# A change to a kernel

A Trainium2 kernel in raw Bass. Each change is traced through the code before it is run; then its result is given, and at the end why.

## The inputs

From the reference program:

~~~python
D_MODEL = 1024
BATCH = 1
SEQ = 1024
DEPTH = 1
DEC_BATCH = 8
DEC_SEQ = 8
PAST_LEN = 1024
PAGE_SIZE = 128
MIX_WIDTH = D_MODEL
LRU_WIDTH = MIX_WIDTH // 2
LRU_BLOCKS = 8
LRU_BLOCK = LRU_WIDTH // LRU_BLOCKS
CONV_WIDTH = 4
LRU_C = 8.0
ATTN_HEADS = 8
HEAD_DIM = (MIX_WIDTH - LRU_WIDTH) // ATTN_HEADS
KV_HEADS = 2
GROUP = ATTN_HEADS // KV_HEADS
WINDOW = 128
ROPE_THETA = 10000.0
N_MEM = 256
X_HEADS = 4
X_HEAD_DIM = D_MODEL // X_HEADS
D_FF = 2816
EPS = 1e-6
Q_WIDTH = ATTN_HEADS * HEAD_DIM
KV_WIDTH = KV_HEADS * HEAD_DIM
IN_COLS = 2 * LRU_WIDTH + Q_WIDTH + 2 * KV_WIDTH
kernel_name = 'hymba_rglru_swa_macaron_memxattn_step'
~~~

The reference program's inputs, by name, type and shape:

~~~text
x_prompt: float32 [1, 1024, 1024]
x_sample: float32 [8, 8, 1024]
mem_prompt: float32 [1, 256, 1024]
cache_mem_k: float32 [1, 8, 256, 4, 256]
cache_mem_v: float32 [1, 8, 256, 4, 256]
cache_swa_k: float32 [1, 8, 128, 2, 64]
cache_swa_v: float32 [1, 8, 128, 2, 64]
state_conv: float32 [1, 8, 3, 512]
state_lru_h: float32 [1, 8, 512]
g_ffn1: float32 [1, 1024]
w1_gate: float32 [1, 1024, 2816]
w1_up: float32 [1, 1024, 2816]
w1_down: float32 [1, 2816, 1024]
g_mix: float32 [1, 1024]
w_in: float32 [1, 1024, 1792]
conv_w: float32 [1, 4, 512]
conv_b: float32 [1, 512]
w_a: float32 [1, 8, 64, 64]
b_a: float32 [1, 512]
w_i: float32 [1, 8, 64, 64]
b_i: float32 [1, 512]
lam: float32 [1, 512]
sink: float32 [1, 8]
g_lru_out: float32 [1, 512]
g_attn_out: float32 [1, 512]
w_out: float32 [1, 1024, 1024]
g_xattn: float32 [1, 1024]
g_mem: float32 [1, 1024]
w_cq: float32 [1, 1024, 1024]
w_ck: float32 [1, 1024, 1024]
w_cv: float32 [1, 1024, 1024]
w_co: float32 [1, 1024, 1024]
g_ffn2: float32 [1, 1024]
w2_gate: float32 [1, 1024, 2816]
w2_up: float32 [1, 1024, 2816]
w2_down: float32 [1, 2816, 1024]
g_final: float32 [1024]
~~~

## The kernel

This version passes the check below. Parts that the changes do not touch are left out, as marked.

~~~python
from contextlib import ExitStack
import numpy as np
import concourse.bass as bass
from concourse import mybir
F32 = mybir.dt.float32
F32R = mybir.dt.float32r
ALU = mybir.AluOpType
ACT = mybir.ActivationFunctionType
AX_X = mybir.AxisListType.X
P = 128
D = 1024
KT = D // P
SEQ = 1024
NS, LS = 8, 8
TS = NS * LS
T = TS + SEQ
# ... lines 17 to 23 left out
WIN = 128
NB = SEQ // WIN
KVH = 2
GRP = NH // KVH
NM = 256
# ... lines 29 to 31 left out
IN_T = (2 * LRU + NH * HD + 2 * KVH * HD) // P
NEG = -1.0e30
CH = [(0, 364), (364, 362), (726, 362)]
NC = len(CH)
M_U, M_G, M_Q, M_K, M_V = 0, 4, 8, 12, 13
DOWN_BANKS = (6, 7, 0, 3, 1, 4, 2, 5)
COLS = {}
_n = 0
for _name, _w in [("g_ffn1", KT), ("g_mix", KT), ("g_xattn", KT), ("g_ffn2", KT), ("g_mem", KT), ("g_final", KT),
                  ("g_lru_out", LT), ("g_attn_out", LT), ("conv_w", 4 * LT), ("conv_b", LT), ("b_a", LT),
                  ("b_i", LT), ("lam", LT), ("sink", NH), ("sink_s", 4), ("h0", LT * NS), ("hist", LT * NS * 3)]:
    COLS[_name] = (_n, _w)
    _n += _w
NCST = _n
# ... lines 46 to 52 stand in the diff
SUM0 = {k: sum(1 if j == "mem" else NC for j in NORMS[:n]) for n, k in enumerate(NORMS)}
SPLIT0 = {k: n * NC * KT for n, k in enumerate(("ffn1", "mix", "cat", "xattn", "co", "ffn2"))}
def groups_before(pair):
    return max(base + (min(pair, b) - a) * each for a, b, base, each in GROUPS if pair > a) if pair else 0
class Steps:
    def __init__(self, eng, sem, base=0):
        self.eng, self.sem, self.base, self.n = eng, sem, base, 0
    def mark(self, ins):
        self.n += 1
        ins.then_inc(self.sem, 1)
        return self.base + self.n
    def done(self, ins):
        self.eng.wait_ge(self.sem, self.mark(ins))
def build(nc, t_in, t_out):
    ctx = ExitStack()
    with ctx:
        def sem(name):
            return ctx.enter_context(nc.semaphore(name))
        START = 16512
        LIMIT = 229344
        def at(name, shape, off, dt=F32):
            size = 4 * int(np.prod(shape[1:]))
            assert off % 32 == 0 and off + size <= LIMIT, (name, off, size)
            return nc.alloc_sbuf_tensor_at(name, shape, dt, offset=off)
        ROW = 4 * T
        X0 = START
        A0 = X0 + KT * ROW
        RS0 = A0 + 2 * KT * ROW
        W0 = RS0 + ROW
        C0 = W0 + 6 * 4096
        P0 = C0 + 928 + 512 + 576
        x = at("x", [P, KT, T], X0)
        act_hi = at("act_hi", [P, KT, T], A0, F32R)
# ... lines 86 to 93 stand in the diff
        small = at("small", [P, NSM], C0 + 1440)
        ACC0 = P0 + 68608
        lrup = at("lrup", [P, 8, LT], ACC0 + 2 * ROW)
        acc = at("acc", [P, T], ACC0)
        sq = at("sq", [P, T], ACC0 + ROW)
        ff_raw_up = at("ff_raw_up", [P, KT, P], P0)
        ff_raw_down = at("ff_raw_down", [P, KT, P], P0 + 4096)
# ... lines 101 to 108 left out
        mix = at("mix", [P, IN_T, T], P0)
# ... lines 110 to 112 left out
        bd = at("bd", [P, LT, 2, P], P0 + M_V * ROW)
        mem_kT = at("mem_kT", [P, KT, NM], P0 + M_G * ROW)
        mem_v = at("mem_v", [P, 2, D], P0 + M_G * ROW + 8192)
        mem_raw = at("mem_raw", [P, KT, NM], P0 + M_G * ROW + 8192)
        cur = [A0]
        def here(name, shape, dt=F32):
            tns = at(name, shape, cur[0], dt)
            cur[0] += -(-4 * int(np.prod(shape[1:])) // 32) * 32
            assert cur[0] <= RS0, name
            return tns
        rope_cos = here("rope_cos", [P, T])
        rope_sin = here("rope_sin", [P, T])
        masks = here("masks", [P, 2, 2 * WIN])
# ... lines 126 to 131 left out
        v_b = here("v_b", [P, WIN])
        v_n = [here(f"v_n{s}", [P, KVH * HD]) for s in range(2)]
        rot_q = here("rot_q", [P, GRP, WIN])
        rot_k = here("rot_k", [P, WIN])
        st8 = here("st8", [P, 8, NH])
        memn_hi = here("memn_hi", [P, KT, NM], F32R)
        memn_lo = here("memn_lo", [P, KT, NM], F32R)
# ... lines 139 to 163 left out
        ps = ctx.enter_context(nc.psum_tensor("ps", [P, 8, 512], F32))
# ... lines 165 to 167 left out
        def cd(name, j):
            return cst[:, bass.ds(j + COLS[name][0], 1)]
# ... lines 170 to 186 left out
        w_split = [sem(f"w_split{s}") for s in range(2)]
        w_mm = [sem(f"w_mm{s}") for s in range(2)]
# ... lines 189 to 203 left out
        lru_normed = sem("lru_normed")
        swa_tab = sem("swa_tab")
        rope_tab = sem("rope_tab")
        rot_mm, rope_done = sem("rot_mm"), sem("rope_done")
        sc_mm, sc_taken, nmax_done, exp_done, p_done = (
            sem("sc_mm"), sem("sc_taken"), sem("nmax_done"), sem("exp_done"), sem("p_done"))
        pt_mm, pt_ev = sem("pt_mm"), sem("pt_ev")
# ... lines 211 to 216 stand in the diff
        s_rot_mm, s_rope, s_sc_mm, s_nmax, s_exp, s_p = (
            sem("s_rot_mm"), sem("s_rope"), sem("s_sc_mm"), sem("s_nmax"), sem("s_exp"), sem("s_p"))
        s_pt_mm, s_pt_ev, s_pv_mm, s_o_ev = sem("s_pt_mm"), sem("s_pt_ev"), sem("s_pv_mm"), sem("s_o_ev")
        x_tab = sem("x_tab")
        ckv_in = [sem(f"ckv_in{s}") for s in range(2)]
        xq_st, x_sc_mm, x_nmax, x_exp, x_p = sem("xq_st"), sem("x_sc_mm"), sem("x_nmax"), sem("x_exp"), sem("x_p")
        x_pt_mm, x_pt_ev, x_pv_mm, x_o_ev, x_own = (
# ... lines 224 to 230 left out
        def _(sp):
            def load_gu(f, w, t, first=False):
                if not first:
# ... lines 234 to 236 left out
            def load_down(f, w, j, first=False):
                if not first:
# ... lines 239 to 241 left out
            def load_ffn(f, w):
                load_gu(f, w, 1)
                load_down(f, w, 0, first=True)
                load_gu(f, w, 2)
                load_gu(f, w, 3)
                with sp.Fori(1, FI - 1) as i:
# ... lines 248 to 251 left out
            def load_pairs(a, b):
                with sp.Fori(a, b) as p:
                    for s in range(2):
                        sp.wait_ge(w_split[s], p)
# ... lines 256 to 258 left out
            for c, (o, n) in enumerate(CH):
                sp.dma_start(x[:, :, o:o + n], t_in["x"][:, :, o:o + n]).then_inc(x_in[c], 16)
                if c == 0:
                    load_gu(f, t_in["w_ffn1"], 0, first=True)
# ... lines 263 to 269 left out
            load_pairs(1, PAIR_KV + 1)
            sp.wait_ge(w_mm[1], groups_before(PAIR_KV))
            for dst, src in ((rotm, "rotm"), (rope_cos, "cos"), (rope_sin, "sin"), (ident, "ident")):
                sp.dma_start(dst[:, :], t_in[src]).then_inc(rope_tab, 16)
            sp.dma_start(masks[:, :, :], t_in["masks"]).then_inc(swa_tab, 16)
# ... lines 275 to 280 left out
            load_pairs(PAIR_KV + 1, PAIR_CO)
            sp.wait_ge(w_mm[1], groups_before(PAIR_CO))
# ... lines 283 to 289 left out
            with sp.Fori(1, NS // 2) as i:
# ... lines 291 to 293 left out
            load_pairs(PAIR_CO + 1, PAIRS)
            f = ffn["ffn2"]
            sp.wait_ge(act_lo_done, SPLIT0["co"] + NC * KT)
            sp.wait_ge(w_split[0], PAIRS)
            sp.wait_ge(w_split[1], PAIRS)
            load_gu(f, t_in["w_ffn2"], 0, first=True)
            load_ffn(f, t_in["w_ffn2"])
        @block.gpsimd
        def _(pool):
            def split(raw, hi, lo, steps, last=None):
                one = ones[:, :].unsqueeze(1).to_broadcast([P, KT, P])
                steps.done(pool.tensor_tensor(hi[:, :, :], raw[:, :, :], one, ALU.mult))
                ins = pool.tensor_tensor(lo[:, :, :], raw[:, :, :], hi[:, :, :].bitcast(F32), ALU.subtract)
                steps.done(ins) if last is None else ins.then_inc(last, 1)
            def split_gu(f, t, s):
                pool.wait_ge(f["gu_in"], (t + 1) * 32)
                steps = Steps(pool, f["pool_own"], t * 3)
                split(w_raw[0], w_hi[s], w_lo[s], steps)
                split(ff_raw_up, up_hi[s], up_lo[s], steps, f["gu_split"])
            def split_down(f, j):
                pool.wait_ge(f["dn_in"], (j + 1) * 32)
                steps = Steps(pool, f["pool_dn"], j * 3)
                split(w_raw[1], dn_hi[0], dn_lo[0], steps)
                split(ff_raw_down, dn_hi[1], dn_lo[1], steps, f["dn_split"])
            def split_ffn(f):
# ... lines 319 to 323 left out
                with pool.Fori(1, FI - 1) as i:
# ... lines 325 to 332 left out
            def split_plain(s, p):
                pool.wait_ge(w_in[s], (p + 1) * 16)
                split(w_raw[s], w_hi[s], w_lo[s], Steps(pool, w_pool, p * 2 + s), w_split[s])
            f = ffn["ffn1"]
            pool.wait_ge(ones_set, 1)
            split_gu(f, 0, 0)
            split_ffn(f)
# ... lines 340 to 350 stand in the diff
            split_gu(f, 0, 0)
            pool.wait_ge(w_mm[1], groups_before(PAIRS))
            split_ffn(f)
        @block.tensor
        def _(pe):
            def three(out, pairs, first, last):
                ins = None
                for n, (wh, wl, ah, al) in enumerate(pairs):
                    end = last and n == len(pairs) - 1
                    pe.matmul(out, wh, ah, start=(first and n == 0), stop=False)
                    pe.matmul(out, wh, al, start=False, stop=False)
                    ins = pe.matmul(out, wl, ah, start=False, stop=end)
                return ins
            def product(out, wh, wl, c, feed):
                o, n = CH[c]
                for k in range(KT):
                    if feed:
                        pe.wait_ge(act_lo_done, SPLIT0[feed] + c * KT + k + 1)
                    ins = three(out, [(wh[:, k, :], wl[:, k, :], act_hi[:, k, o:o + n], act_lo[:, k, o:o + n])],
                                k == 0, k == KT - 1)
                return ins
# ... lines 372 to 378 left out
            def gu(f, t, s, feed=None, taken=None, norm=None):
                pe.wait_ge(f["gu_split"], t + 1)
                for c, (o, n) in enumerate(CH):
                    if taken:
                        taken(c)
                    product(ps[:, c, 0:n], w_hi[s], w_lo[s], c, feed).then_inc(f["gate_mm"], 1)
# ... lines 385 to 387 left out
            def down(f, j, t_before):
                pe.wait_ge(f["dn_split"], j + 1)
                for n_ in range(KT * NC):
# ... lines 391 to 398 left out
                    three(ps[:, bank, 0:n], [(dn_hi[s][:, m, :], dn_lo[s][:, m, :], hid_hi[s][:, o:o + n],
                                              hid_lo[s][:, o:o + n]) for s in range(2)], True, True)\
                        .then_inc(f["dn_mm"], 1)
            def ffn_layer(f, key, before):
# ... lines 403 to 415 left out
                with pe.Fori(1, FI) as i:
# ... lines 417 to 420 left out
            def tile(stage, p, s, n0, feed=None, norm=None):
                pe.wait_ge(w_split[s], p + 1)
                for c, (o, n) in enumerate(CH):
                    pe.wait_ge(g_ev[stage], n0 + c + 1)
                    ins = product(ps[:, 3 * s + c, 0:n], w_hi[s], w_lo[s], c, feed)
                    ins.then_inc(w_mm[s], 1)
                    if norm and c == 1:
                        sum_squares(norm, CH, KT)
            def plain(stage, pair0, pairs, feed, norm=None):
                tile(stage, pair0, 0, 0, feed=feed, norm=norm)
                tile(stage, pair0, 1, NC)
                with pe.Fori(1, pairs) as i:
                    for s in range(2):
                        tile(stage, i + pair0, s, i * (2 * NC) + s * NC)
            pe.wait_ge(ones_set, 1)
            ffn_layer(ffn["ffn1"], "ffn1", lambda: None)
            def lru_gates(ct):
                pe.wait_ge(conv_back, ct + 1)
                if ct == 0:
                    pe.wait_ge(bd_in, 16)
                    pe.wait_ge(ssq_ev, SUM0["mix"] + NC)
                for j in range(2 * NC):
# ... lines 443 to 446 left out
                    pe.matmul(ps[:, 6 + n_ % 2, 0:n], bd[:, ct, j // NC, :], mix[:, M_U + ct, o:o + n],
                              start=True, stop=True).then_inc(lru_mm, 1)
            plain("in", PAIR_IN, 4, "mix", norm="mix")
# ... lines 450 to 453 left out
            pe.wait_ge(lru_ev, LT * 2 * NC)
            sum_squares("lru", CH, LT)
            pe.wait_ge(ssq_ev, SUM0["lru"] + NC)
            sum_squares("mem", [(0, NM)], 1)
            pe.wait_ge(ssq_ev, SUM0["mem"] + 1)
            pe.wait_ge(g_ev["in"], 6 + 3 * IN_T)
            pe.wait_ge(rope_tab, 64)
# ... lines 461 to 472 stand in the diff
                pe.wait_ge(rope_done, b + 1)
                pe.wait_ge(sc_taken, b + 1)
                for h in range(NH):
                    kv, g = divmod(h, GRP)
                    r = slice(kv * HD, kv * HD + HD)
                    for half in range(2):
                        k = k_r[1 - s] if half == 0 else k_r[s]
                        ins = pe.matmul(ps[:, h // 2, (h % 2) * 256 + half * WIN:(h % 2) * 256 + half * WIN + WIN],
# ... lines 481 to 487 stand in the diff
                pe.wait_ge(pt_ev, b * 2 + kv + 1)
                for g in range(GRP):
                    for half in range(2):
                        ins = pe.transpose(ps[:, 4 + half, g * WIN:(g + 1) * WIN],
# ... lines 492 to 548 stand in the diff
            pe.matmul(ps[:, 6, 256:256 + TS], rotm[:, :], mix[:, M_K, 0:TS], start=True, stop=True)\
              .then_inc(s_rot_mm, 1)
            pe.wait_ge(pt_ev, NB * 2 + 1)
            for b in range(NS):
                pe.transpose(ps[0:LS, 4 + b // 4, (b % 4) * P:(b % 4 + 1) * P], mix[:, M_V, b * LS:(b + 1) * LS],
                             ident[:, :]).then_inc(s_rot_mm, 1)
            pe.wait_ge(s_rope, 1)
            pe.wait_ge(sc_taken, NB + 1)
            for b in range(NS):
                for kv in range(KVH):
                    r = slice(kv * HD, kv * HD + HD)
                    q = qs_r[r, b, :, :]
                    out = ps[32 * (b % 4):32 * (b % 4) + 32, (b // 4) * 2 + kv, 0:WIN + LS]
                    pe.matmul(out[:, 0:WIN], q, kc_T[r, b, :], start=True, stop=True)
                    ins = pe.matmul(out[:, WIN:WIN + LS], q, ks_r[r, b * LS:(b + 1) * LS], start=True, stop=True)
            ins.then_inc(s_sc_mm, 1)
            pe.wait_ge(s_p, 1)
            for t in range(4):
                pe.transpose(ps[:, 2, t * P:(t + 1) * P], ss_m[:, t, 0:WIN], ident[:, :])
                ins = pe.transpose(ps[0:LS, 3, t * P:(t + 1) * P], ss_m[:, t, WIN:WIN + LS], ident[:, :])
            ins.then_inc(s_pt_mm, 1)
            pe.wait_ge(s_pt_ev, 3)
            for b in range(NS):
                for kv in range(KVH):
                    t, j = (b // 4) * 2 + kv, b % 4
                    r = slice(kv * HD, kv * HD + HD)
                    out = ps[r, 6, b * 32:(b + 1) * 32]
                    pe.matmul(out, v_c[:, b, r], pcs_T[:, t, 32 * j:32 * j + 32], start=True, stop=False)
                    ins = pe.matmul(out, vs_n[:, b, r], pns_T[:, t, 32 * j:32 * j + 32], start=False, stop=True)
            ins.then_inc(s_pv_mm, 1)
            sum_squares("attn", CH, LT)
            plain("out", PAIR_OUT, 4, "cat")
# ... lines 581 to 583 left out
            def x_scores(b, half, s):
                pe.wait_ge(xq_st, b + 1)
                pe.wait_ge(x_exp, b + 1)
                for h in range(XH):
                    for d in range(2):
                        pe.matmul(ps[:, h // 2, (h % 2) * NM:(h % 2 + 1) * NM], xq_b[:, 2 * h + d, :],
                                  mem_kT[:, 2 * h + d, :], start=(d == 0), stop=(d == 1))
                pe.wait_ge(ckv_in[s], half * 32 + 32)
                for h in range(XH):
                    for d in range(2):
                        ins = pe.matmul(ps[32 * h:32 * h + 32, 2, 0:NM], qs_b[:, 2 * h + d, :],
                                        ck_T[s][:, 2 * h + d, :], start=(d == 0), stop=(d == 1))
                ins.then_inc(x_sc_mm, 1)
            def x_turn(b, s):
# ... lines 598 to 600 left out
                for h in range(XH):
                    for mt in range(2):
                        pe.transpose(ps[:, 3 + mt, h * P:(h + 1) * P], xs_m[s][:, h, mt * P:(mt + 1) * P],
                                     x_id[:, :])
                for mt in range(2):
                    ins = pe.transpose(ps[:, 5, mt * P:(mt + 1) * P], ys_m[s][:, mt * P:(mt + 1) * P], x_id[:, :])
                ins.then_inc(x_pt_mm, 1)
            def x_weigh(b, s):
                pe.wait_ge(x_pt_ev, b + 2)
                for kt in range(KT):
                    for mt in range(2):
                        pe.matmul(ps[:, 6 + kt // 4, (kt % 4) * P:(kt % 4 + 1) * P],
                                  mem_v[:, mt, kt * P:(kt + 1) * P], xp_T[:, mt, kt // 2, :],
                                  start=(mt == 0), stop=(mt == 1))
                for kt in range(KT):
                    for mt in range(2):
                        h = kt // 2
                        ins = pe.matmul(ps[:, 5, 256 + kt * LS:256 + (kt + 1) * LS],
                                        cv_n[s][:, mt, kt * P:(kt + 1) * P], yp_T[:, mt, 32 * h:32 * h + LS],
                                        start=(mt == 0), stop=(mt == 1))
                ins.then_inc(x_pv_mm, 1)
            def x_step(b, half, s, more=True):
                if more:
# ... lines 624 to 627 left out
            with pe.Fori(0, NB // 2 - 1) as i:
                x_step(i * 2, i, 0)
                x_step(i * 2 + 1, i, 1)
            x_step(NB - 2, NB // 2 - 1, 0)
            x_step(NB - 1, NB // 2 - 1, 1, more=False)
# ... lines 633 to 636 left out
        def _(act):
            def squares(key, tiles, src, ready):
                for m in range(tiles):
                    square(key, m, src(m), ready)
            def square(key, m, src, ready):
                ready(m)
                if not (isinstance(m, int) and m == 0):
                    act.wait_ge(sq_used, m + SQ0[key])
                act.activation(sq[:, :], src, ACT.Square).then_inc(sq_done, 1)
# ... lines 646 to 648 left out
            def hi_parts(key, src, gain=None, ready=None):
                for c, (o, n) in enumerate(CH):
                    if ready:
                        ready(c)
                    for k in range(KT):
                        act.activation(act_hi[:, k, o:o + n], src(k)[:, o:o + n], ACT.Copy,
# ... lines 655 to 664 left out
            def ffn_layer(f, after):
                ffn_tile(f, 0, 0, None)
                ffn_tile(f, 1, 1, None)
                with act.Fori(1, FI) as i:
# ... lines 669 to 680 left out
            ffn_layer(ffn["ffn1"], "mix")
            hi_parts("mix", x_tile, "g_mix")
            rms("mix", T)
            for ct in range(LT):
                act.wait_ge(conv_done, ct + 1)
                act.activation(mix[:, M_U + ct, :], t_conv[:, :], ACT.Copy).then_inc(conv_back, 1)
            act.wait_ge(g_ev["in"], 6 + 8 * NC)
            act.activation(mix[:, M_G:M_G + LT, :], mix[:, M_G:M_G + LT, :], ACT.Gelu_apprx_tanh)\
# ... lines 689 to 709 left out
            squares("lru", LT, lambda m: mix[:, M_U + m, :], lambda m: None)
# ... lines 711 to 715 left out
            act.activation(memn_hi[:, :, :], mem_raw[:, :, :], ACT.Copy).then_inc(memn_hi_done, 1)
# ... lines 717 to 722 left out
            def take_v(b, s):
                act.wait_ge(vt_mm, b + 1)
                act.activation(v_n[s][:, :], ps[:, 7, WIN:2 * WIN], ACT.Copy).then_inc(vt_ev, 1)
            def block_step(b, s, more=True):
                for kv in range(KVH):
                    act.wait_ge(pt_mm, b * 2 + kv + 1)
                    act.activation(p_T[:, :, kv * GRP:(kv + 1) * GRP, :], ps[:, 4:6, :], ACT.Copy)\
                       .then_inc(pt_ev, 1)
                if more:
                    exps(b + 1, 1 - s)
                    take_v(b + 1, 1 - s)
            act.sem_inc(pt_ev, 1)
            exps(0, 0)
            take_v(0, 0)
            with act.Fori(0, NB // 2 - 1) as i:
                block_step(i * 2, 0)
                block_step(i * 2 + 1, 1)
            block_step(NB - 2, 0)
            act.wait_ge(rope_done, NB)
            act.wait_ge(vt_ev, NB)
            act.dma_start(t_out["k_prompt"], k_r[1][:, :]).then_inc(stored, 16)
            act.dma_start(t_out["v_prompt"], v_n[1][:, :]).then_inc(stored, 16)
            block_step(NB - 1, 1, more=False)
# ... lines 746 to 770 left out
            act.dma_start(t_out["mem_k"], mem_kT[:, :, :]).then_inc(stored, 16)
            act.dma_start(t_out["mem_v"], mem_v[:, :, :]).then_inc(stored, 16)
# ... lines 773 to 780 left out
            act.wait_ge(w_mm[1], groups_before(PAIR_CQ))
# ... lines 782 to 804 left out
            act.wait_ge(x_pv_mm, NB)
            act.wait_ge(x_o_ev, 1 + NB)
            hi_parts("co", lambda k: xq[:, k, :])
            plain_squares("co", "ffn2")
            act.wait_ge(w_mm[1], groups_before(PAIRS))
# ... lines 810 to 819 left out
        def _(dve):
            own = Steps(dve, dve_own)
            def take_out(out, src):
                return dve.tensor_scalar(out, src, 1.0, None, ALU.mult)
            def add_square(key, m):
                dve.wait_ge(sq_done, m + (SQ0[key] + 1))
                if isinstance(m, int) and m == 0:
# ... lines 827 to 839 left out
            def lo_parts(key, src, gain=None):
                for c, (o, n) in enumerate(CH):
                    for k in range(KT):
                        dve.wait_ge(act_hi_done, SPLIT0[key] + c * KT + k + 1)
                        hi = act_hi[:, k, o:o + n].bitcast(F32)
                        if gain:
                            ins = dve.scalar_tensor_tensor(out=act_lo[:, k, o:o + n], in0=src(k)[:, o:o + n],
                                                           scalar=c_(gain, k), in1=hi, op0=ALU.mult,
                                                           op1=ALU.subtract)
                        else:
                            ins = dve.tensor_tensor(act_lo[:, k, o:o + n], src(k)[:, o:o + n], hi, ALU.subtract)
                        ins.then_inc(act_lo_done, 1)
# ... lines 852 to 883 left out
            def ffn_layer(f, key, after):
# ... lines 885 to 889 left out
                with dve.Fori(1, FI) as i:
# ... lines 891 to 906 left out
            def scaled_take(stage, s, p, dst):
                for c, (o, n) in enumerate(CH):
                    dve.wait_ge(w_mm[s], slot_groups(stage, p, c))
                    dve.tensor_tensor(dst[:, o:o + n], ps[:, 3 * s + c, 0:n], rstd[:, o:o + n], ALU.mult)\
                       .then_inc(g_ev[stage], 1)
            def slot_groups(stage, p, c):
                a, _, base, each = GROUPS[0] if stage == "in" else GROUPS[2]
                return p * each + (base - a * each + c + 1)
# ... lines 915 to 939 left out
            ffn_layer(ffn["ffn1"], "ffn1", "mix")
            lo_parts("mix", x_tile, "g_mix")
            dve.sem_inc(g_ev["in"], 6)
            inverse_rms("mix", D)
            def take_in(a, b):
                with dve.Fori(a, b) as p:
                    for s in range(2):
                        scaled_take("in", s, p, mix[:, bass.ds(p * 2 + s, 1), :].squeeze(1))
            take_in(0, 2)
            own.base, own.n = own.base + own.n, 0
            dve.wait_ge(g_ev["in"], 6 + 4 * NC)
            for ct in range(LT):
                u = mix[:, M_U + ct, :]
# ... lines 953 to 963 left out
                for d in (1, 2, 3):
# ... lines 965 to 967 left out
                    for n_, (to, src) in enumerate(parts):
                        ins = dve.scalar_tensor_tensor(out=to, in0=src, scalar=w, in1=to, op0=ALU.mult, op1=ALU.add)
                        if d == 3 and n_ == 2:
                            ins.then_inc(conv_done, 1)
                        else:
                            own.done(ins)
            take_in(2, 4)
            def lru_tile(ct):
                u, g = mix[:, M_U + ct, :], mix[:, M_G + ct, :]
# ... lines 977 to 1000 left out
            for m in range(8, IN_T):
                if m < 8 + LT:
                    lru_tile(m - 8)
                scaled_take("in", m % 2, m // 2, mix[:, m, :])
            def norm_tiles(first, gain, before):
                for ct in range(LT):
                    tile_ = mix[:, first + ct, :]
# ... lines 1008 to 1022 left out
            dve.tensor_tensor(memn_lo[:, :, :], mem_raw[:, :, :], memn_hi[:, :, :].bitcast(F32), ALU.subtract)\
               .then_inc(memn_lo_done, 1)
            dve.memset(k_r[1][:, :], 0.0)
            own.done(dve.memset(v_n[1][:, :], 0.0))
            own.done(dve.tensor_scalar(st8[:, 7, :], c_("sink", 0, NH), HD ** 0.5, None, ALU.mult))
            dve.sem_inc(sc_taken, 1)
            dve.sem_inc(o_ev, 1)
            dve.sem_inc(kv_ev, 1)
            dve.wait_ge(rope_tab, 64)
            def blk(b):
# ... lines 1033 to 1094 stand in the diff
            dve.tensor_tensor(rot_q[:, :, 0:TS], ps[:, 6, 0:256].rearrange("p (g w) -> p g w", g=GRP),
                              over(sin, GRP, TS), ALU.mult)
            dve.tensor_tensor(rot_k[:, 0:TS], ps[:, 6, 256:256 + TS], sin, ALU.mult)
            dve.tensor_tensor(q_r[:, :, 0:TS], mix[:, M_Q:M_Q + GRP, 0:TS], over(cos, GRP, TS), ALU.mult)
            own.done(dve.tensor_tensor(ks_r[:, :], mix[:, M_K, 0:TS], cos, ALU.mult))
            dve.tensor_tensor(qs_r[:, :, :, :].rearrange("p b g t -> p g b t"),
                              q_r[:, :, 0:TS].rearrange("p g (b t) -> p g b t", b=NS),
                              rot_q[:, :, 0:TS].rearrange("p g (b t) -> p g b t", b=NS), ALU.add)
            dve.tensor_tensor(ks_r[:, :], ks_r[:, :], rot_k[:, 0:TS], ALU.add).then_inc(s_rope, 1)
# ... lines 1104 to 1117 left out
            dve.tensor_copy(mix[:, M_Q:M_Q + GRP, 0:TS].rearrange("p g (b t) -> p g b t", b=NS),
# ... lines 1119 to 1124 left out
            def cat_tile(k):
                return mix[:, M_U + k, :] if k < LT else mix[:, M_Q + k - LT, :]
            lo_parts("cat", cat_tile)
            def plain_residual(stage, pair0, key):
                def take(m, p, s):
                    to = x[:, m, :] if isinstance(m, int) else x[:, bass.ds(m, 1), :].squeeze(1)
                    for c, (o, n) in enumerate(CH):
                        dve.wait_ge(w_mm[s], slot_groups(stage, p, c))
                        dve.tensor_tensor(to[:, o:o + n], ps[:, 3 * s + c, 0:n], to[:, o:o + n], ALU.add)\
# ... lines 1134 to 1136 left out
                for s in range(2):
                    take(s, pair0, s)
                with dve.Fori(1, KT // 2) as i:
                    for s in range(2):
                        take(i * 2 + s, i + pair0, s)
                dve.wait_ge(g_ev[stage], 6 + NC * KT)
            plain_residual("out", PAIR_OUT, "xattn")
# ... lines 1144 to 1146 left out
            with dve.Fori(0, KT // 2) as i:
                for s in range(2):
                    scaled_take("cq", s, i + PAIR_CQ, xq[:, bass.ds(i * 2 + s, 1), :].squeeze(1))
            dve.wait_ge(g_ev["cq"], 6 + NC * KT)
            def xcol(b):
                return bass.ds(b * P + TS, P)
            def x_stage(b):
                dve.tensor_copy(qs_b[:, :, :], xq[:, :, bass.ds(b * LS, 32)])
                dve.tensor_copy(xq_b[:, :, :], xq[:, :, xcol(b)]).then_inc(xq_st, 1)
            def x_soft(b, s, steps):
                dve.wait_ge(x_sc_mm, b + 1)
                steps.mark(dve.tensor_reduce(xst[:, s, 0, :], ps[:, 0:2, :].rearrange("p a (h w) -> p (a h) w", w=NM),
                                             AX_X, ALU.max))
                steps.done(dve.tensor_reduce(yst[:, 4 * s:4 * s + 1], ps[:, 2, 0:NM], AX_X, ALU.max))
# ... lines 1161 to 1163 left out
            def x_norm(b, s, steps):
                dve.wait_ge(x_exp, b + 2)
                steps.mark(dve.reciprocal(xst[:, s, 3, :], xst[:, s, 2, :]))
                steps.done(dve.reciprocal(yst[:, 4 * s + 3:4 * s + 4], yst[:, 4 * s + 2:4 * s + 3]))
# ... lines 1168 to 1171 left out
            X_STEPS = 4
            def x_take(b):
                dve.wait_ge(x_pv_mm, b + 1)
                take_out(xq[:, :, xcol(b)], ps[:, 6:8, :].rearrange("p a (k w) -> p (a k) w", w=P))
                dve.tensor_copy(xq[:, :, bass.ds(b * LS, LS)],
                                ps[:, 5, 256:256 + TS].rearrange("p (k w) -> p k w", w=LS)).then_inc(x_o_ev, 1)
            def x_step(b, s, more=True, stage=True):
                if more:
                    steps = Steps(dve, x_own, (b + 1) * X_STEPS)
                    x_soft(b + 1, 1 - s, steps)
                    if stage:
                        x_stage(b + 2)
                    x_norm(b + 1, 1 - s, steps)
# ... lines 1185 to 1187 left out
            first = Steps(dve, x_own, 0)
            x_soft(0, 0, first)
            x_stage(1)
            x_norm(0, 0, first)
            with dve.Fori(0, NB // 2 - 1) as i:
                x_step(i * 2, 0)
                x_step(i * 2 + 1, 1)
            x_step(NB - 2, 0, stage=False)
            x_step(NB - 1, 1, more=False)
            dve.wait_ge(x_o_ev, 1 + NB)
# ... lines 1198 to 1205 left out
_OUTS = {
    "y": (P, KT, T), "mem_k": (P, KT, NM), "mem_v": (P, 2, D), "k_prompt": (P, WIN), "v_prompt": (P, KVH * HD),
    "k_sample": (P, NS, WIN), "v_sample": (WIN, NS, KVH * HD), "small": (P, NSM),
}
def tables():
    half = HD // 2
    inv = (10000.0 ** (-np.arange(half) / half)).astype(np.float32)
    pos = np.concatenate([np.tile(1024 + np.arange(LS), NS), np.arange(SEQ)]).astype(np.float32)
    ang = np.tile(inv, P // half)[:, None] * pos[None, :]
    rot = np.zeros((P, P), np.float32)
    for m in range(P):
        if m % HD < half:
            rot[m + half, m] = -1.0
        else:
            rot[m - half, m] = 1.0
    i, j = np.arange(WIN)[:, None], np.arange(2 * WIN)[None, :]
    band = np.where((j > i) & (j <= i + WIN), 0.0, NEG).astype(np.float32)
    start = np.where(j >= WIN, band, np.float32(NEG))
    masks = np.stack([start, band], axis=1)
    tok, key = (np.arange(P) % LS)[:, None], np.arange(WIN + LS)[None, :]
    mask_s = np.where((key > tok) & (key <= tok + WIN), 0.0, NEG).astype(np.float32)
    return {"cos": np.cos(ang).astype(np.float32), "sin": np.sin(ang).astype(np.float32), "rotm": rot,
            "ident": np.eye(P, dtype=np.float32), "masks": np.ascontiguousarray(masks), "mask_s": mask_s}
def kernel(**inputs):
    import concourse.bacc as bacc
    from concourse.bass_utils import run_bass_kernel_spmd
    a = {k: np.asarray(v) for k, v in inputs.items()}
    def per_tile(v):
        return v.reshape(-1, P).T
    def lhs_tiles(w):
        k, m = w.shape
        return w.reshape(k // P, P, m // P, P).transpose(2, 1, 0, 3)
    heads = [kv * GRP + g for g in range(GRP) for kv in range(KVH)]
    perm = np.concatenate([np.arange(h * HD, (h + 1) * HD) for h in heads])
    w_in = a["w_in"][0]
# ... lines 1241 to 1247 stand in the diff
    def ffn_weights(n):
        return np.stack([lhs_tiles(a[f"w{n}_gate"][0]), lhs_tiles(a[f"w{n}_up"][0]),
                         a[f"w{n}_down"][0].reshape(FT, P, KT, P)], axis=1)
    tokens = np.concatenate([a["x_sample"].reshape(TS, D), a["x_prompt"][0]])
    def feature_major(v):
        return v.T.reshape(-1, P, v.shape[0]).transpose(1, 0, 2)
    bd = np.zeros((P, LT, 2, P), np.float32)
    nb = LRU // 8
    for g in range(8):
        r = slice((g % 2) * nb, (g % 2 + 1) * nb)
# ... lines 1258 to 1260 left out
    sink_s = np.tile(np.repeat(sink.reshape(KVH, GRP).T, LS, axis=0), (4, 2))
    parts = {
# ... lines 1263 to 1266 left out
        "conv_w": np.concatenate([per_tile(a["conv_w"][0, j]) for j in range(4)], axis=1),
        "sink": np.tile(sink, (P, 1)),
        "sink_s": sink_s,
        "h0": a["state_lru_h"][0].T.reshape(LT, P, NS).transpose(1, 0, 2).reshape(P, LT * NS),
        "hist": a["state_conv"][0].transpose(2, 0, 1).reshape(LT, P, NS, 3).transpose(1, 0, 2, 3)
        .reshape(P, LT * NS * 3),
    }
    host = {
        "x": feature_major(tokens),
        "cst": np.concatenate([parts[k] for k in COLS], axis=1),
        "w_ffn1": ffn_weights(1), "w_ffn2": ffn_weights(2), "w_plain": plain, "bd": bd,
        "mem": feature_major(a["mem_prompt"][0]),
        "kc": a["cache_swa_k"][0].transpose(2, 3, 0, 1).reshape(P, NS, WIN),
        "vc": a["cache_swa_v"][0].transpose(1, 0, 2, 3).reshape(WIN, NS, KVH * HD),
        "ck": a["cache_mem_k"][0].reshape(NS, NM, KT, P).transpose(0, 3, 2, 1),
        "cv": a["cache_mem_v"][0].reshape(NS, 2, P, D).transpose(0, 2, 1, 3),
        **tables(),
    }
    host = {k: np.ascontiguousarray(v) for k, v in host.items()}
# ... lines 1286 to 1291 left out
    y = o["y"].transpose(2, 1, 0).reshape(T, D)
    small = o["small"]
    conv_p = small[:, SM_CP:SM_CS].reshape(P, LT, 3).transpose(2, 1, 0).reshape(1, 1, 3, LRU)
    conv_s = small[:, SM_CS:SM_HP].reshape(P, LT, NS, 3).transpose(2, 3, 1, 0).reshape(1, NS, 3, LRU)
    h_p = small[:, SM_HP:SM_HS].T.reshape(1, 1, LRU)
    h_s = small[:, SM_HS:].reshape(P, LT, NS).transpose(2, 1, 0).reshape(1, NS, LRU)
    return (
        y[TS:].reshape(1, SEQ, D), y[:TS].reshape(NS, LS, D),
        o["mem_k"].transpose(2, 1, 0).reshape(1, 1, NM, XH, XD),
        o["mem_v"].transpose(1, 0, 2).reshape(1, 1, NM, XH, XD),
        o["k_prompt"].T.reshape(1, 1, WIN, KVH, HD), o["v_prompt"].reshape(1, 1, WIN, KVH, HD),
        conv_p, h_p,
        o["k_sample"].transpose(1, 2, 0).reshape(1, NS, WIN, KVH, HD),
        o["v_sample"].transpose(1, 0, 2).reshape(1, NS, WIN, KVH, HD),
        conv_s, h_s,
    )
~~~

## The check

Each version is built for the chip and then run in the instruction-level simulator with its race detector on. The run must end, and the outputs must be finite and agree with the reference within bounds. A version can fail by a data race, a semaphore race, a deadlock, NaN or inf, wrong values, a read of memory that it has not written, or a refusal by the build. The simulator fills memory that was never written with NaN and refuses most reads of bytes that still belong to an earlier tile.

## Change 1, to the kernel above

~~~diff
--- before.py
+++ after.py
@@ -46,7 +46,7 @@
 SM_CP, SM_CS, SM_HP, SM_HS = 0, LT * 3, LT * 3 + LT * NS * 3, LT * 3 + LT * NS * 3 + LT
 NSM = SM_HS + LT * NS
 PAIR_IN, PAIR_KV, PAIR_OUT, PAIR_CQ, PAIR_CO, PAIRS = 0, 7, 15, 19, 23, 27
-GROUPS = [(PAIR_IN, PAIR_KV, 0, NC), (PAIR_KV, PAIR_OUT, 7 * NC, 1), (PAIR_OUT, PAIRS, 7 * NC + 8, NC)]
+GROUPS = [(PAIR_IN, PAIR_KV, 0, NC), (PAIR_KV, PAIR_OUT, 7 * NC, 0), (PAIR_OUT, PAIRS, 7 * NC, NC)]
 NORMS = ("ffn1", "mix", "lru", "mem", "attn", "xattn", "ffn2", "final")
 _TILES = {"lru": LT, "mem": 1, "attn": LT}
 SQ0 = {k: sum(_TILES.get(j, KT) for j in NORMS[:n]) for n, k in enumerate(NORMS)}
@@ -86,8 +86,10 @@
         act_lo = at("act_lo", [P, KT, T], A0 + KT * ROW, F32R)
         rstd = at("rstd", [P, T], RS0)
         w_raw = [at(f"w_raw{s}", [P, KT, P], W0 + s * 4096) for s in range(2)]
-        w_hi = [at(f"w_hi{s}", [P, KT, P], W0 + 8192 + s * 4096, F32R) for s in range(2)]
-        w_lo = [at(f"w_lo{s}", [P, KT, P], W0 + 16384 + s * 4096, F32R) for s in range(2)]
+        w_hi2 = at("w_hi2", [P, 2, KT, P], W0 + 8192, F32R)
+        w_lo2 = at("w_lo2", [P, 2, KT, P], W0 + 16384, F32R)
+        w_hi = [w_hi2[:, s, :, :] for s in range(2)]
+        w_lo = [w_lo2[:, s, :, :] for s in range(2)]
         assert NCST * 4 <= 928 and NSM * 4 <= 576
         cst = at("cst", [P, NCST], C0)
         ones = at("ones", [P, P], C0 + 928)
@@ -211,6 +213,7 @@
         vt_mm, vt_ev = sem("vt_mm"), sem("vt_ev")
         pv_mm, o_ev = sem("pv_mm"), sem("o_ev")
         kv_ev = sem("kv_ev")
+        rot_ev, v_st, mem_mm = sem("rot_ev"), sem("v_st"), sem("mem_mm")
         swa_own = sem("swa_own")
         mem_in = sem("mem_in")
         kvc_in = sem("kvc_in")
@@ -340,11 +343,26 @@
             for s in range(2):
                 pool.wait_ge(f["up_mm"], (FT - 1 + s) * NC)
                 split_plain(s, 0)
-            for pair0, pair1, base, each in GROUPS:
-                with pool.Fori(max(pair0, 1), pair1) as p:
+            def split_pairs(first, last, pair0, base):
+                with pool.Fori(first, last) as p:
                     for s in range(2):
-                        pool.wait_ge(w_mm[s], p * each + (base - pair0 * each))
+                        pool.wait_ge(w_mm[s], p * NC + (base - pair0 * NC))
                         split_plain(s, p)
+            split_pairs(1, PAIR_KV + 1, PAIR_IN, 0)
+            for s in range(2):
+                pool.wait_ge(mem_mm, 1 + s)
+                split_plain(s, PAIR_KV + 1)
+            with pool.Fori(1, NB // 2) as i:
+                for s in range(2):
+                    pool.wait_ge(mem_mm, i * 4)
+                    split_plain(s, i * 2 + PAIR_KV)
+                for s in range(2):
+                    pool.wait_ge(mem_mm, i * 4 + (1 + s))
+                    split_plain(s, i * 2 + (PAIR_KV + 1))
+            for s in range(2):
+                pool.wait_ge(mem_mm, 2 * NB)
+                split_plain(s, PAIR_OUT)
+            split_pairs(PAIR_OUT + 1, PAIRS, PAIR_OUT, 7 * NC)
             f = ffn["ffn2"]
             pool.wait_ge(w_mm[0], groups_before(PAIRS))
             pool.wait_ge(stored, 16 * 9)
@@ -461,12 +479,13 @@
             def blk(b):
                 return bass.ds(b * WIN + TS, WIN)
             def rotate(b):
-                if not isinstance(b, int) or b > 0:
-                    pe.wait_ge(o_ev, b)
+                if not (isinstance(b, int) and b == 0):
+                    pe.wait_ge(rot_ev, b)
+                if not isinstance(b, int) or b > 1:
+                    pe.wait_ge(o_ev, b - 1)
+                    pe.wait_ge(vt_ev, b - 1)
+                    pe.wait_ge(kv_ev, b * 2 - 3)
                 pe.matmul(ps[:, 6, :], rotm[:, :], mix[:, M_Q:M_Q + GRP, blk(b)], start=True, stop=True)
-                if not isinstance(b, int) or b > 0:
-                    pe.wait_ge(vt_ev, b)
-                    pe.wait_ge(kv_ev, b * 2 - 1)
                 pe.matmul(ps[:, 7, 0:WIN], rotm[:, :], mix[:, M_K, blk(b)], start=True, stop=True)\
                   .then_inc(rot_mm, 1)
             def scores(b, s):
@@ -481,7 +500,7 @@
                                         q_r[r, g, :], k[r, :], start=True, stop=True)
                 ins.then_inc(sc_mm, 1)
             def turn_v(b):
-                pe.wait_ge(rope_done, b + 1)
+                pe.wait_ge(v_st, b + 1)
                 pe.wait_ge(kv_ev, b * 2 + 1)
                 pe.transpose(ps[:, 7, WIN:2 * WIN], v_b[:, :], ident[:, :]).then_inc(vt_mm, 1)
             def turn_p(b, s, kv):
@@ -492,57 +511,56 @@
                                            s_m[s][:, kv * GRP + g, half * WIN:(half + 1) * WIN], ident[:, :])
                 ins.then_inc(pt_mm, 1)
             def weigh(b, s, kv):
+                pe.wait_ge(pt_ev, b * 2 + kv + 2)
                 for half in range(2):
                     v = v_n[1 - s] if half == 0 else v_n[s]
                     ins = pe.matmul(ps[kv * HD:(kv + 1) * HD, 6, :], v[:, kv * HD:(kv + 1) * HD],
                                     p_T[:, half, kv * GRP:(kv + 1) * GRP, :], start=(half == 0), stop=(half == 1))
                 return ins
-            def memory_tile(b, s):
-                pe.wait_ge(w_split[s], b + (PAIR_KV + 1))
-                pe.wait_ge(kv_ev, b * 2 + s + 1)
-                if s == 0:
-                    pe.wait_ge(vt_ev, b + 1)
-                for mt in range(1 if s == 0 else 2):
-                    for k in range(KT):
-                        if s == 0:
-                            out = ps[:, 7, 256:512]
-                            ins = three(out, [(w_hi[0][:, k, :], w_lo[0][:, k, :], memn_hi[:, k, :],
-                                               memn_lo[:, k, :])], k == 0, k == KT - 1)
-                        else:
-                            r = slice(mt * P, (mt + 1) * P)
-                            out = ps[:, 7, 256 + mt * P:256 + (mt + 1) * P]
-                            ins = three(out, [(memn_hi[:, k, r], memn_lo[:, k, r], w_hi[1][:, k, :],
-                                               w_lo[1][:, k, :])], k == 0, k == KT - 1)
-                ins.then_inc(w_mm[s], 1)
-            def block_step(b, s, more=True):
+            def memory_tile(b, s, j):
+                for slot in ((j,) if s == 0 else (0, 1)):
+                    pe.wait_ge(w_split[slot], b + (PAIR_KV + 1))
+                pe.wait_ge(kv_ev, b * 2 + j + 1)
+                out = ps[:, 7, 256:512]
+                for k in range(KT):
+                    if s == 0:
+                        ins = three(out, [(w_hi[j][:, k, :], w_lo[j][:, k, :], memn_hi[:, k, :],
+                                           memn_lo[:, k, :])], k == 0, k == KT - 1)
+                    else:
+                        r = slice(j * P, (j + 1) * P)
+                        ins = three(out, [(memn_hi[:, k, r], memn_lo[:, k, r], w_hi2[:, :, k, :],
+                                           w_lo2[:, :, k, :])], k == 0, k == KT - 1)
+                ins.then_inc(mem_mm, 1)
+            def block_step(b, s, more=True, rot=True):
                 if more:
-                    rotate(b + 1)
+                    scores(b + 1, 1 - s)
                 pe.wait_ge(p_done, b + 1)
                 turn_p(b, s, 0)
-                if more:
-                    pe.wait_ge(rope_done, b + 2)
-                memory_tile(b, 0)
+                if rot:
+                    rotate(b + 2)
                 turn_p(b, s, 1)
-                if more:
-                    scores(b + 1, 1 - s)
-                if not more:
+                pe.wait_ge(vt_ev, b + 1)
+                if rot:
+                    pe.wait_ge(rot_ev, b + 3)
+                else:
                     pe.wait_ge(o_ev, b + 1)
-                pe.wait_ge(pt_ev, b * 2 + 2)
+                memory_tile(b, s, 0)
                 weigh(b, s, 0)
-                memory_tile(b, 1)
-                pe.wait_ge(pt_ev, b * 2 + 3)
+                memory_tile(b, s, 1)
                 weigh(b, s, 1).then_inc(pv_mm, 1)
                 if more:
                     turn_v(b + 1)
             rotate(0)
             scores(0, 0)
+            rotate(1)
+            pe.wait_ge(rot_ev, 2)
             turn_v(0)
             pe.wait_ge(memn_lo_done, 1)
             with pe.Fori(0, NB // 2 - 1) as i:
                 block_step(i * 2, 0)
                 block_step(i * 2 + 1, 1)
-            block_step(NB - 2, 0)
-            block_step(NB - 1, 1, more=False)
+            block_step(NB - 2, 0, rot=False)
+            block_step(NB - 1, 1, more=False, rot=False)
             pe.wait_ge(kvc_in, 48)
             pe.wait_ge(o_ev, NB + 1)
             pe.matmul(ps[:, 6, 0:GRP * TS], rotm[:, :], mix[:, M_Q:M_Q + GRP, 0:TS], start=True, stop=True)
@@ -1033,62 +1051,81 @@
                 return bass.ds(b * WIN + TS, WIN)
             def over(ap, n, w):
                 return ap.unsqueeze(1).to_broadcast([P, n, w])
-            SWA_STEPS = 13
-            def rope(b, s, steps):
-                cos, sin = rope_cos[:, blk(b)], rope_sin[:, blk(b)]
+            def rope_read(b):
+                sin = rope_sin[:, blk(b)]
                 dve.wait_ge(rot_mm, b + 1)
-                if not (isinstance(b, int) and b == 0):
-                    dve.wait_ge(sc_mm, b)
-                    dve.wait_ge(vt_mm, b)
                 dve.tensor_tensor(rot_q[:, :, :], ps[:, 6, :].rearrange("p (g w) -> p g w", g=GRP),
                                   over(sin, GRP, WIN), ALU.mult)
-                steps.mark(dve.tensor_tensor(rot_k[:, :], ps[:, 7, 0:WIN], sin, ALU.mult))
+                dve.tensor_tensor(rot_k[:, :], ps[:, 7, 0:WIN], sin, ALU.mult).then_inc(rot_ev, 1)
+            def rope(b, s, steps):
+                cos = rope_cos[:, blk(b)]
                 dve.tensor_tensor(q_r[:, :, :], mix[:, M_Q:M_Q + GRP, blk(b)], over(cos, GRP, WIN), ALU.mult)
-                dve.tensor_copy(v_b[:, :], mix[:, M_V, blk(b)])
                 steps.done(dve.tensor_tensor(k_r[s][:, :], mix[:, M_K, blk(b)], cos, ALU.mult))
+                dve.wait_ge(rot_ev, b + 1)
                 dve.tensor_tensor(q_r[:, :, :], q_r[:, :, :], rot_q[:, :, :], ALU.add)
                 dve.tensor_tensor(k_r[s][:, :], k_r[s][:, :], rot_k[:, :], ALU.add).then_inc(rope_done, 1)
-            def softmax(b, s, steps, mask):
+            def add_mask(b, s, mask):
                 dve.wait_ge(sc_mm, b + 1)
                 dve.tensor_tensor(s_m[s][:, :, :], ps[:, 0:4, :].rearrange("p a (h w) -> p (a h) w", w=2 * WIN),
                                   over(mask, NH, 2 * WIN), ALU.add).then_inc(sc_taken, 1)
+            def maxima(b, s, steps):
                 dve.wait_ge(sc_taken, b + 2)
                 steps.done(dve.tensor_reduce(st8[:, 0, :], s_m[s][:, :, :], AX_X, ALU.max))
                 steps.done(dve.tensor_tensor(st8[:, 0, :], st8[:, 0, :], st8[:, 7, :], ALU.max))
                 steps.done(dve.tensor_scalar(st8[:, 1, :], st8[:, 0, :], -(HD ** -0.5), None, ALU.mult))
                 dve.tensor_tensor(st8[:, 2, :], st8[:, 1, :], c_("sink", 0, NH), ALU.add).then_inc(nmax_done, 1)
+            def probabilities(b, s, steps):
                 dve.wait_ge(exp_done, b + 1)
                 steps.done(dve.tensor_tensor(st8[:, 5, :], st8[:, 3, :], st8[:, 4, :], ALU.add))
                 steps.done(dve.reciprocal(st8[:, 6, :], st8[:, 5, :]))
                 dve.tensor_tensor(s_m[s][:, :, :], s_m[s][:, :, :],
                                   st8[:, 6, :].unsqueeze(2).to_broadcast([P, NH, 2 * WIN]), ALU.mult)\
                    .then_inc(p_done, 1)
-            STEPS_A_BLOCK = 7
-            def block_step(b, s, mask, more=True):
-                steps = Steps(dve, swa_own, (b + 1) * STEPS_A_BLOCK)
+            def stage_v(b):
+                if not (isinstance(b, int) and b == 0):
+                    dve.wait_ge(vt_mm, b)
+                take_out(v_b[:, :], mix[:, M_V, blk(b)]).then_inc(v_st, 1)
+            ROPE_STEPS, SWA_STEPS = 1, 5
+            def block_step(b, s, more=True, rot=True):
+                steps = Steps(dve, swa_own, b * (ROPE_STEPS + SWA_STEPS) + (2 * ROPE_STEPS + SWA_STEPS))
                 if more:
-                    rope(b + 1, 1 - s, steps)
-                dve.wait_ge(w_mm[0], b + (groups_before(PAIR_KV) + 1))
-                take_out(mem_kT[:, bass.ds(b, 1), :].squeeze(1), ps[:, 7, 256:512]).then_inc(kv_ev, 1)
+                    add_mask(b + 1, 1 - s, masks[:, 1, :])
+                if rot:
+                    rope_read(b + 2)
                 if more:
-                    softmax(b + 1, 1 - s, steps, mask)
-                    assert steps.n == STEPS_A_BLOCK
-                dve.wait_ge(w_mm[1], b + (groups_before(PAIR_KV) + 1))
-                take_out(mem_v[:, :, bass.ds(b * P, P)], ps[:, 7, 256:512].rearrange("p (m d) -> p m d", m=2))\
-                   .then_inc(kv_ev, 1)
+                    maxima(b + 1, 1 - s, steps)
+                if rot:
+                    rope(b + 2, s, steps)
+                if more:
+                    stage_v(b + 1)
+                for j in range(2):
+                    dve.wait_ge(mem_mm, b * 2 + j + 1)
+                    if s == 0:
+                        to, src = mem_kT[:, bass.ds(b + j, 1), :].squeeze(1), ps[:, 7, 256:512]
+                    else:
+                        to, src = mem_v[:, j, bass.ds(b * P - P, 2 * P)], ps[:, 7, 256:512]
+                    take_out(to, src).then_inc(kv_ev, 1)
+                if more:
+                    probabilities(b + 1, 1 - s, steps)
+                    assert steps.n == SWA_STEPS + (ROPE_STEPS if rot else 0)
                 dve.wait_ge(pv_mm, b + 1)
                 take_out(mix[:, M_Q:M_Q + GRP, blk(b)], ps[:, 6, :].rearrange("p (g w) -> p g w", g=GRP))\
-                   .then_inc(o_ev, 1)
+                    .then_inc(o_ev, 1)
             first = Steps(dve, swa_own, 0)
+            rope_read(0)
             rope(0, 0, first)
+            stage_v(0)
             dve.wait_ge(swa_tab, 16)
-            softmax(0, 0, first, masks[:, 0, :])
-            band = masks[:, 1, :]
+            add_mask(0, 0, masks[:, 0, :])
+            maxima(0, 0, first)
+            rope_read(1)
+            rope(1, 1, first)
+            probabilities(0, 0, first)
             with dve.Fori(0, NB // 2 - 1) as i:
-                block_step(i * 2, 0, band)
-                block_step(i * 2 + 1, 1, band)
-            block_step(NB - 2, 0, band)
-            block_step(NB - 1, 1, None, more=False)
+                block_step(i * 2, 0)
+                block_step(i * 2 + 1, 1)
+            block_step(NB - 2, 0, rot=False)
+            block_step(NB - 1, 1, more=False, rot=False)
             own.base, own.n = own.base + own.n, 0
             dve.wait_ge(s_rot_mm, 1)
             cos, sin = rope_cos[:, 0:TS], rope_sin[:, 0:TS]
@@ -1241,7 +1278,8 @@
     q0 = 2 * LRU
     w_in = np.concatenate([w_in[:, :q0], w_in[:, q0:q0 + NH * HD][:, perm], w_in[:, q0 + NH * HD:]], axis=1)
     w_out = np.concatenate([a["w_out"][0][:LRU], a["w_out"][0][LRU:][perm]], axis=0)
-    kv_tiles = np.stack([lhs_tiles(a["w_ck"][0]), lhs_tiles(a["w_cv"][0])], axis=1).reshape(2 * KT, P, KT, P)
+    kv_tiles = np.stack([lhs_tiles(a[w][0]).reshape(KT // 2, 2, P, KT, P) for w in ("w_ck", "w_cv")], axis=1)
+    kv_tiles = kv_tiles.reshape(2 * KT, P, KT, P)
     plain = np.concatenate([lhs_tiles(w_in), kv_tiles, lhs_tiles(w_out), lhs_tiles(a["w_cq"][0]),
                             lhs_tiles(a["w_co"][0])])
     plain = plain.reshape(PAIRS, 2, P, KT, P).transpose(1, 0, 2, 3, 4)
~~~

### Trace

1. Hunks in order.
 - `GROUPS`: the KV entry adds 0, the later base becomes `7 * NC`.
 - `w_hi`/`w_lo` become views of `w_hi2`/`w_lo2`.
 - New semaphores `rot_ev`, `v_st`, `mem_mm`.
 - Pool: KV pairs wait on `mem_mm`.
 - PE: `rotate`, `turn_v`, `weigh`, `memory_tile` and `block_step` change (banks 0-7), and rotation runs two blocks ahead.
 - DVE: `rope` is split, softmax is split in three, `stage_v` is new, `swa_own` counts and the K/V evacuation change.
 - Host: `kv_tiles` order.

2. Counts of `w_mm`. `groups_before(7)` = 21, `groups_before(15)` = 21, `groups_before(23)` = 21+24 = 45, `groups_before(27)` = 57. PE now marks `w_mm[s]` 3 times for each of pairs 0..6 (21) and 15..26 (36), total 57. `slot_groups` for pair 15, c=0 gives 45 + (21-45+1) = 22, the first new group. The counts agree.

3. Views. `w_hi2` takes 2·8·128·4 = 8192 bytes at W0+8192, `w_lo2` 8192 at W0+16384. View s starts at +4096·s, the old addresses. For odd blocks the moving operand is `w_hi2[:, :, k, :]`, 2×128 = 256 columns at one partition step, and the output is 256 fp32 in bank 7. That is legal in size and stays in one bank.

4. Host order. The stack has shape [4, 2, 2, ...], so the flat order is ck0, ck1, cv0, cv1, ck2, ck3. Pair 7 = ck0/ck1, pair 8 = cv0/cv1, pair 14 = cv6/cv7. Block b uses pair b+7 and waits `w_split[slot]` for b+8. Even b stores to `mem_kT` tile b+j from slot j. Odd b stores memory rows j into columns (b-1)·128 .. +256: b=1 gives 0..255, b=7 gives 768..1023. These match the weights.

5. Could Pool overwrite a slot still being read? Pair 7 waits `w_mm` 21. Pair 8 slot s waits `mem_mm` 1+s, after block 0's tile s. Pair 9 (i=1) waits 4, all of block 1, needed since both of its tiles read both slots. Pair 10 waits 5+s. Pair 14 (i=3) waits 13+s, and pair 15 waits 16. Pair 16 waits 48-24 = 24, after pair 15. `w_pool` bases p·2+s still run in sequence. No overwrite.

6. Bank 6. In `block_step(b)`, `rotate(b + 2)` waits `rot_ev` b+2 (block b+1's rotation read) and `o_ev` b+1; with the initial 1, that is block b-1's output taken. Before `weigh`, PE waits `rot_ev` b+3, so `rope_read(b+2)` has finished. In steps 6 and 7, `o_ev` b+1 replaces it. For `rotate(1)`, `rot_ev` 1 suffices, since nothing has been weighed. `weigh` for kv 0 and 1 writes separate quadrants, and the flags of one do not clear the other.

7. Bank 7 has three parties. `rotate(b+2)` waits `vt_ev` b+1 and `kv_ev` 2b+1. The ACT read of block b's V is over, and both K/V reads of block b-1 are over (initial 1 plus 2b). `memory_tile(b, s, 0)` follows `vt_ev` b+1 and `rot_ev` b+3; tile 1 waits `kv_ev` 2b+2. `turn_v(b+1)` waits `kv_ev` 2b+3, so no DVE read overlaps; ACT then reads alone until `vt_ev` b+2. At the start, `rot_ev` 2 precedes `turn_v(0)`. The removed `vt_mm` wait in `rope` reappears in `stage_v`. The accumulation groups in bank 7 never interleave with another `start`.

8. Does `rope(b+2, s)` destroy live `q_r` or `k_r[s]`? `add_mask(b+1)` waits `sc_mm` b+2 earlier on the same engine, so `scores(b+1)` has finished reading both. Its target `k_r[s]` then holds block b, no longer needed; `scores(b+2)` uses `k_r[1-s]` = block b+1. In the prologue, the zeroed `k_r[1]` is read by `scores(0,0)`, then `rope(1,1)` overwrites it after `sc_mm` 1. The K store waits `rope_done` 8, and no later printed rope touches it.

9. Same-engine reads. `rope` waits `rot_ev` b+1 before adding `rot_q` and `rot_k`. The mark sits on the second write, and VectorE's queue is strict FIFO. `steps.done` covers the two products before the adds. `rot_q` is rewritten only after `rope_done`, passed through scores and `sc_mm`.

10. `swa_own`. Prologue: rope 1, maxima 3, rope 1, probabilities 2 = 7, equal to the base at b=0. Each rotating step adds 3+1+2 = 6: bases 7, 13, ..., 43 at b=6. Step 6 adds 5, reaching 48. Step 7's base of 49 is never used, as it marks nothing. The assertion holds in both forms.

11. `s_m` and `st8`. `add_mask(b+1, 1-s)` overwrites block b-1's probabilities. `scores(b+1)` is issued after both `turn_p(b-1)` calls, and matmuls complete in order, so `sc_mm` b+2 closes it. `maxima(b+1)` follows the earlier `exp_done` b+1 wait, so ACT no longer reads the old maxima. The `exps` body is left out. Reader and writer counts on `nmax_done`, `exp_done` and `p_done` remain one per block.

12. `p_T`, `v_n`, `v_b`. `turn_p(b, s, 1)` precedes `weigh(b, s, 0)`, as before the change, but ACT then writes heads 4..7 while PE reads heads 0..3. The scratch banks 4 and 5 are guarded by `pt_ev` 2b+2. `take_v(b+1)` overwrites block b-1's V after `vt_mm` b+2, issued behind both weighs. `stage_v(b+1)` waits `vt_mm` b+1, and `turn_v(b+1)` waits `v_st` b+2.

13. Deadlock? Prologue: rotate(0), rope_read and rope(0), scores(0), add_mask and maxima(0), rotate(1) after `rot_ev` 1, rope(1), probabilities(0) after ACT's exps(0). Then turn_v(0) needs `rot_ev` 2 and `v_st` 1, both available. Step b: scores(b+1) needs `rope_done` b+2 and `sc_taken` b+2 from before. DVE's add_mask and rope_read follow from PE work issued before memory tile 0. DVE reaches the tile 0 take without needing ACT's next exps; ACT needs both `turn_p` calls, which PE issues first. `probabilities(b+1)` needs exps(b+1), fed by maxima before the takes. Pool's pair 8 slot 1 needs tile 1 of block 0, which needs no pair 8. Step 7 waits `o_ev` 8, given by step 6. No cycle appears.

14. Tail. The sample phase waits `o_ev` 9, `sc_taken` 9 and `pt_ev` 17, all still reached. `kv_ev` ends at 17 as before. The waits guarding the memory stores, and any omitted use of the old `SWA_STEPS`, are not printed and carry no weight.

15. Weighing. No fault was found in slots, banks, counts or ordering. The riskiest new access is the two-ahead rotation in banks 6 and 7, closed by `pe.wait_ge(rot_ev, b + 3)` together with the `o_ev`, `vt_ev` and `kv_ev` waits in `rotate`. The forecast is a pass.

Verdict before the run: it passes the check (chance of passing: 88 in 100).

### Result

The version passed the check.

## Why change 1 passed

A near version read memory that it had not written, or went out of bounds:

~~~text
RuntimeError: Attempt to read data for sbuf tensor w_hi2_59 (id: 16) accessed memory that's potentially conflicting with
  - w_hi0_55 (line 76, 
~~~

From that version to this one:

~~~diff
--- before.py
+++ after.py
@@ -87,8 +87,8 @@
         rstd = at("rstd", [P, T], RS0)
         w_raw = [at(f"w_raw{s}", [P, KT, P], W0 + s * 4096) for s in range(2)]
-        w_hi = [at(f"w_hi{s}", [P, KT, P], W0 + 8192 + s * 4096, F32R) for s in range(2)]
-        w_lo = [at(f"w_lo{s}", [P, KT, P], W0 + 16384 + s * 4096, F32R) for s in range(2)]
         w_hi2 = at("w_hi2", [P, 2, KT, P], W0 + 8192, F32R)
         w_lo2 = at("w_lo2", [P, 2, KT, P], W0 + 16384, F32R)
+        w_hi = [w_hi2[:, s, :, :] for s in range(2)]
+        w_lo = [w_lo2[:, s, :, :] for s in range(2)]
         assert NCST * 4 <= 928 and NSM * 4 <= 576
         cst = at("cst", [P, NCST], C0)
~~~

The easiest place to break is the new 256-column operand. Odd blocks call `three` with `w_hi2[:, :, k, :]` and `w_lo2[:, :, k, :]`, while Pool still writes each half through `w_hi[s]` and `w_lo[s]` in `split_plain`. Here those are `w_hi2[:, s, :, :]` and `w_lo2[:, s, :, :]`: each 8192-byte buffer has one owner, so a half written by Pool counts as written in the tensor that PE reads. The waits on both `w_split` slots at `b + (PAIR_KV + 1)` order both halves before the read.

The near version allocated `w_hi0`, `w_hi1` and `w_hi2` separately over the same addresses. Its message names a read of `w_hi2` conflicting with `w_hi0`. The deciding rule comes from the message and the check: in the simulator, most reads, this matmul operand's included, must go through the tensor that holds the bytes. Equal addresses and correct semaphores did not help there.

The reschedule also holds. Bank 6 passes from rotation to output after `rot_ev` b+3, and back after `o_ev`. Bank 7 is handed over by `rot_ev`, `vt_ev` and `kv_ev`. Pool refills the slots behind `mem_mm`: pair 9 waits for 4, pair 15 for 16.

The trace in hindsight. The forecast was right. Steps 5 to 7 decided it: the `mem_mm` thresholds protect both slots, and the waits of `rotate`, `turn_v`, `memory_tile` and `block_step` order the accesses to banks 6 and 7. Step 3 showed that the halves are views at the old addresses, but did not ask under which tensor the bytes are written, the point on which the near version fell. Steps 11 and 14 touched left-out lines (`exps`, the guards of the memory stores, other uses of `SWA_STEPS`); in the simulator the pass settles those doubts, and on a chip they are not run.

To carry over. When a change adds one wide operand over buffers that were written as separate slots, check that the writers use views of that same allocation, besides checking addresses and waits for every slot it spans.
